# A change to a kernel

A Trainium2 kernel in raw Bass. Each change is traced through the code before it is run; then its result is given, and at the end why.

## The inputs

From the reference program:

~~~python
D_MODEL = 1024
BATCH = 1
SEQ = 256
DEPTH = 1
CHUNK = 64
EPS = 1e-6
GLA_HEADS = 4
GLA_DK = 64
GLA_DV = 128
GLA_GATE_RANK = 16
GLA_GATE_TAU = 16.0
GLA_GATE_BIAS_INIT = 2.0
ATT_HEADS = 8
ATT_DH = 64
N_BACK_CHUNKS = 8
BAND_CHUNKS = N_BACK_CHUNKS + 1
REL_CLIP = 256
MASK_VALUE = -1e30
N_EXPERTS = 32
TOP_K = 4
D_FF = D_MODEL
SWIGLU_ALPHA = 1.702
SWIGLU_LIMIT = 7.0
MOE_BLOCK = 256
GLA_QK_W = GLA_HEADS * GLA_DK
GLA_V_W = GLA_HEADS * GLA_DV
ATT_W = ATT_HEADS * ATT_DH
MIX_W = GLA_V_W + ATT_W
IN_SIZES = (GLA_QK_W, GLA_QK_W, GLA_V_W, GLA_GATE_RANK, GLA_V_W, ATT_W, ATT_W, ATT_W)
IN_W = sum(IN_SIZES)
IN_SPLITS = [int(s) for s in np.cumsum(IN_SIZES)[:-1]]
kernel_name = "hybrid_gla_bandattn_moe_block"
_drawn_inputs = setup_inputs
def setup_inputs(seed: int = 0) -> dict:
    key = jax.random.key(seed)
    ks = jax.random.split(key, 17)
    f32 = jnp.float32
    L, D = DEPTH, D_MODEL
    nrm = lambda k, shape, s: jax.random.normal(k, shape, f32) * s
    return {
        "x": nrm(ks[0], (BATCH, SEQ, D), 1.0),
        "norm1_g": 1.0 + nrm(ks[1], (L, D), 0.02),
        "w_in": nrm(ks[2], (L, D, IN_W), D ** -0.5),
        "gla_gate_up": nrm(ks[3], (L, GLA_GATE_RANK, GLA_QK_W), GLA_GATE_RANK ** -0.5),
        "gla_gate_bias": GLA_GATE_BIAS_INIT + nrm(ks[4], (L, GLA_QK_W), 0.1),
        "gla_norm_g": 1.0 + nrm(ks[5], (L, GLA_DV), 0.02),
        "q_norm_g": 1.0 + nrm(ks[6], (L, ATT_DH), 0.02),
        "k_norm_g": 1.0 + nrm(ks[7], (L, ATT_DH), 0.02),
        "rel_bias": nrm(ks[8], (L, ATT_HEADS, 2 * REL_CLIP + 1), 0.3),
        "w_out": nrm(ks[9], (L, MIX_W, D), MIX_W ** -0.5),
        "norm2_g": 1.0 + nrm(ks[10], (L, D), 0.02),
        "router_w": nrm(ks[11], (L, D, N_EXPERTS), D ** -0.5),
        "router_b": nrm(ks[12], (L, N_EXPERTS), 0.01),
        "moe_w_in": nrm(ks[13], (L, N_EXPERTS, D, 2 * D_FF), D ** -0.5),
        "moe_b_in": nrm(ks[14], (L, N_EXPERTS, 2 * D_FF), 0.01),
        "moe_w_out": nrm(ks[15], (L, N_EXPERTS, D_FF, D), D_FF ** -0.5),
        "moe_b_out": nrm(ks[16], (L, N_EXPERTS, D), 0.01),
    }
def setup_inputs(seed=0):
    import zlib
    import numpy as np
    out = dict(_drawn_inputs(seed))
    spreads = {}
    factors = {'q_norm_g': 3.012,
     'k_norm_g': 8.0,
     'moe_b_in': 8.0,
     'moe_b_out': 8.0,
     'gla_norm_g': 2.912,
     'router_b': 2.815}
    for name, (base, spread) in spreads.items():
        noise = np.random.default_rng([zlib.crc32(name.encode()), seed]).standard_normal(out[name].shape)
        drawn = base * np.exp(spread * noise) if base else spread * noise
        out[name] = __import__('jax').numpy.asarray(drawn.astype(out[name].dtype))
    for name, factor in factors.items():
        out[name] = (out[name] * factor).astype(out[name].dtype)
    return out
~~~

## The kernel

This version passes the check below. Parts that the changes do not touch are left out, as marked.

~~~python
import math
from contextlib import ExitStack
import concourse.bass as bass
from concourse import mybir
P = 128
D = 1024
S = 256
T = S // P
CHUNK = 64
NCH = S // CHUNK
KD = D // P
EPS = 1e-6
# ... lines 13 to 16 left out
NE, TOPK, F = 32, 4, 1024
ALPHA, LIMIT = 1.702, 7.0
SIG_LIMIT = 1.0 / (1.0 + math.exp(-ALPHA * LIMIT))
GROUP = 512
UNITS = 4
# ... lines 22 to 24 left out
PLACE = {g: i for i, g in enumerate(ORDER)}
GROUP_COL = (1552, 2064, 2576, 0, 512, 1040)
LR_COL = 1024
SLOTS = 64
ROUNDS = S // SLOTS
PAIRS = 2
EPI = 2 * PAIRS
ITERS = NE // EPI
SPARE_F = 2048
ROWS_IN, ROWS_OUT = 2, 4
# ... lines 35 to 50 left out
AX = mybir.AxisListType.X
def build(nc, x, norm1_g, w_in, gla_gate_up, gla_gate_bias, gla_norm_g, q_norm_g, k_norm_g,
          rel_bias, w_out, norm2_g, router_w, router_b, moe_w_in, moe_b_in, moe_w_out,
          moe_b_out, out):
    with ExitStack() as ctx:
        def sb(name, shape, dt=F32):
            return ctx.enter_context(nc.sbuf_tensor(name, shape, dt))
# ... lines 58 to 61 left out
                mixes = mix_parts[:, :]
        with nc.sbuf_tensor("split_parts", [P, 5 * SPARE_F], F32R) as split_parts:
            parts = split_parts[:, :]
        ring = sb("ring", [P, RING, CHUNK_F])
        acc = sb("acc", [P, T, D])
        area = sb("area", [P, 15104])
        bias_parts = sb("bias_parts", [P, 3 * D], BF16)
        ident = sb("ident", [P, P])
        later = sb("later", [P, P])
        earlier = sb("earlier", [P, P], BF16)
        ones16 = sb("ones16", [P, P], BF16)
        four_idents = sb("four_idents", [P, NE])
# ... lines 74 to 80 stand in the diff
        gains = sb("gains", [P, 19 + KD])
        w_router = sb("w_router", [P, KD, NE])
        b_router = sb("b_router", [P, NE])
        stat = sb("stat", [P, 128])
        gates = sb("gates", [P, T, NE])
        mask = sb("mask", [P, T, NE], BF16)
# ... lines 87 to 93 stand in the diff
        def part(base, off, *dims):
            n = 1
            for d in dims:
                n *= d
            v = base[:, off:off + n]
            if len(dims) == 1:
                return v
            names = "abc"[:len(dims)]
            return v.rearrange("p (%s) -> p %s" % (" ".join(names), " ".join(names)),
                               **{c: d for c, d in zip(names, dims)})
        def split_part(off, *dims):
            return part(parts, off, *dims)
# ... lines 106 to 146 left out
        extra = [part(area, at, CHUNK_F) for at in (0, 9216)]
# ... lines 148 to 150 left out
        x1 = part(area, 4096, 2, T, GROUP)
        x1T = part(area, 7168, KD, S)
# ... lines 153 to 158 left out
        pick = [part(area, 13632 + 256 * i, T, P) for i in range(PAIRS)]
        pick_gated = [part(area, 6144 + 256 * i, T, P) for i in range(PAIRS)]
        bias_pick = [part(area, 14400 + 64 * i, 64).bitcast(BF16) for i in range(PAIRS)]
        onehot = part(area, 14528, T * TOPK, NE)
        gated_hot = part(area, 14784, T * TOPK, NE)
        route_tmp = part(area, 15040, T, NE)
        bank = [ctx.enter_context(nc.psum_tensor(f"bank{i}", [P, 512], F32)) for i in range(8)]
# ... lines 166 to 205 left out
        x1T_psum, x1T_act, x1T_dve, logit_psum, top_ready, top_expd = map(
            sem, ("x1T_psum", "x1T_act", "x1T_dve", "logit_psum", "top_ready", "top_expd"))
        mask_ready, rank_psum, count_psum, slots_ready, flags_ready = map(
            sem, ("mask_ready", "rank_psum", "count_psum", "slots_ready", "flags_ready"))
        gated_ready, bias_pick_ready = map(sem, ("gated_ready", "bias_pick_ready"))
        chunks_used, route_ready, pack_psum, pack_ready, hidden_psum = map(
            sem, ("chunks_used", "route_ready", "pack_psum", "pack_ready", "hidden_psum"))
# ... lines 213 to 225 left out
        def flag_column(quad, rnd):
            return (rnd - 1) * ITERS + quad
        def all_rounds(eng, run, last=None, more=None):
# ... lines 229 to 233 left out
            with eng.If(eng.value_load(flags[0:1, 24:25], min_val=0, max_val=1) != 0):
# ... lines 235 to 238 left out
                for rnd in range(1, ROUNDS):
                    with eng.Fori(0, ITERS) as quad:
                        col = eng.snap(quad + (rnd - 1) * ITERS)
                        flag = eng.value_load(flags[0:1, bass.ds(col, 1)], min_val=0, max_val=1)
                        with eng.If(flag != 0):
                            it = eng.snap(done, min_val=ITERS, max_val=ITERS * ROUNDS)
                            run(it, quad, rnd)
# ... lines 246 to 258 left out
        def _(sp):
# ... lines 260 to 265 left out
            def fill(buf, full, quad, c, piece=None):
                job, r = divmod(c, JOB_CHUNKS)
                if r < IN_CHUNKS:
                    k, e = divmod(r, 2)
                    rows = slice(k * ROWS_IN * P, (k + 1) * ROWS_IN * P)
                    src = moe_w_in[0, bass.ds(quad * EPI + 2 * job + e, 1), rows, :]
                    src = src.rearrange("a (p b) f -> p a (b f)", b=ROWS_IN)
                else:
                    k, e = divmod(r - IN_CHUNKS, 2)
                    rows = slice(k * ROWS_OUT * P, (k + 1) * ROWS_OUT * P)
                    src = moe_w_out[0, bass.ds(quad * EPI + 2 * job + e, 1), rows, :]
# ... lines 277 to 282 left out
            def fill_ring(slot, quad, c):
                fill(ring[:, slot, :], ring_full[slot], quad, c)
            def fill_piece(slot, quad, c, i):
                fill(ring[:, slot, :], ring_full[slot] if i == PIECES[c] - 1 else piece_full[c][i], quad, c, i)
# ... lines 287 to 307 left out
            sp.dma_start(b_router[:, :], bass.AP(router_b.tensor, router_b.offset, [[0, P], [1, NE]]))\
# ... lines 309 to 355 left out
            def run(it, quad, rnd):
                first = static(it, 0)
                for c in range(RING if first else 0, ITER_CHUNKS):
                    if first and FIRST_EXTRA + RING <= c < 2 * RING:
                        continue
                    if static(it, ITERS - 1) and c in PIECES:
                        if c % 2 == 0:
                            sp.wait_ge(chunks_used, it * ITER_CHUNKS + c - RING + 2)
                            for i in range(PIECES[c]):
                                fill_piece(c % RING, quad, c, i)
                                fill_piece((c + 1) % RING, quad, c + 1, i)
                        continue
                    sp.wait_ge(chunks_used, it * ITER_CHUNKS + c - RING + 1)
                    fill_ring(c % RING, quad, c)
# ... lines 370 to 384 left out
        def _(pool):
            steps = [0]
            def step(ins):
                steps[0] += 1
                ins.then_inc(pool_step, 1)
                pool.wait_ge(pool_step, steps[0])
            step(pool.memset(ident[:, :], 0.0))
            step(pool.memset(eps[:, :], EPS))
            pool.affine_select(out=ident[:, :], in_=ident[:, :], compare_op=ALU.not_equal, fill=1.0,
                               base=0, pattern=[[-1, P]], channel_multiplier=1).then_inc(ident_ready, 1)
            pool.wait_ge(ident_ready, 1)
            step(pool.memset(ones[:, :], 1.0))
            step(pool.memset(w_lr, 0.0))
            pool.memset(gate_up, 0.0).then_inc(pads_ready, 1)
            step(pool.memset(chunk_of[:, :], 0.0))
            step(pool.memset(state[:, :, :, :], 0.0))
            step(pool.memset(chunk_of[0:64, 0:1], 1.0))
            step(pool.memset(chunk_of[64:128, 1:2], 1.0))
            step(pool.affine_select(out=later[:, :], in_=ones[:, :], compare_op=ALU.is_gt, fill=0.0,
                                    base=0, pattern=[[-1, P]], channel_multiplier=1))
            step(pool.affine_select(out=area[:, o:o + P], in_=ones[:, :], compare_op=ALU.is_gt, fill=0.0,
                                    base=0, pattern=[[1, P]], channel_multiplier=-1))
            step(pool.tensor_copy(earlier[:, :], area[:, o:o + P]))
            step(pool.tensor_copy(ones16[:, :], ones[:, :]))
# ... lines 409 to 415 stand in the diff
            step(pool.iota(pair_first[:, :], [[2, NE // 2]], base=0, channel_multiplier=0,
                           allow_small_or_imprecise_dtypes=True))
            for i in range(3):
                step(pool.iota(expert_diff[32 * i:32 * i + 32, :], [[-1, 2], [0, 64]], base=0,
                               channel_multiplier=1, allow_small_or_imprecise_dtypes=True))
            step(pool.memset(expert_diff[96:128, :], -5.0))
            pool.memset(bias_parts[96:128, :], 0.0).then_inc(consts_ready, 1)
            pool.wait_ge(bias_in, 48)
            pool.tensor_scalar(bias_raw[32:64, :], bias_raw[32:64, :], 1.0, None, ALU.add).then_inc(bias_one, 1)
        @block.scalar
        def _(act):
            act.dma_start(params[0:8, :], norm1_g[0].rearrange("(k p) -> k p", p=P)).then_inc(g1_in, 16)
            units = [0]
            def high_parts(count):
                for n in range(units[0], units[0] + count):
                    at, i = divmod(n, UNITS)
                    g = ORDER[at]
                    act.wait_ge(w_in_full[g] if at else w_first_full[i], 16)
                    if n >= SPLITS:
                        act.wait_ge(units_used, n - SPLITS + 1)
                    act.activation(w_high[n % SPLITS], w_buf[g][:, 2 * i:2 * i + 2, :], ACT.Copy)\
                        .then_inc(w_high_ready, 1)
                units[0] += count
            def hT_high_part(n):
                half, t = divmod(n, 2)
                act.wait_ge(hT_written, n + 1)
                act.activation(hT_high[:, 4 * half:4 * half + 4, t * P:(t + 1) * P],
                               hT[:, 4 * half:4 * half + 4, t * P:(t + 1) * P], ACT.Copy)\
                    .then_inc(hT_high_ready, 1)
            def sum_of_squares(t):
                act.wait_ge(x_in[t], 16)
                act.activation(x_squares[:, t, :], acc[:, t, :], ACT.Square, accum_out=stat[:, t:t + 1])\
                    .then_inc(sq1, 1)
            def project_out(g):
                at = PLACE[g]
                act.wait_ge(units_used, UNITS * (at + 1))
                for t in range(T):
                    act.activation(proj[:, t, g * GROUP:(g + 1) * GROUP], bank[4 + 2 * (at % 2) + t][:, :],
                                   ACT.Copy, scale=stat[:, t:t + 1]).then_inc(proj_ready, 1)
# ... lines 455 to 461 left out
            def roots(g):
                act.wait_ge(qk_summed, 2 * g + 2)
                act.activation(stat[:, 32 + 16 * g:48 + 16 * g], stat[:, 64 + 16 * g:80 + 16 * g], ACT.Sqrt,
                               bias=eps[:, 0:1], scale=1.0 / ADH).then_inc(qk_root, 1)
            def turned(n):
# ... lines 467 to 469 left out
                act.activation(dst[:, 2 * (n % 2):2 * (n % 2) + 2, :],
                               bank[(2, 3, 0, 1)[n]][:, :].rearrange("p (a b) -> p a b", a=2), ACT.Copy,
                               scale=gains[:, gain:gain + 1]).then_inc(qkT_ready, 1)
            def exps(t, heads):
                act.wait_ge(max_ready, t + 1)
                for h in heads:
                    ins = act.activation(scores[t][:, h, :], scores[t][:, h, :], ACT.Exp,
                                         bias=stat[:, 8 + 8 * t + h:9 + 8 * t + h],
                                         accum_out=stat[:, 96 + 8 * t + h:97 + 8 * t + h])
                    if h == AH - 1:
                        ins.then_inc(exp_ready, 1)
            def probs_turned(n):
                act.wait_ge(probT_psum, n + 1)
                dst = probT[0][:, 4 * (n % 2):4 * (n % 2) + 4, P * (n // 2):P * (n // 2) + P]
                act.activation(dst, bank[4 + n % 2][:, :].rearrange("p (a b) -> p a b", a=4), ACT.Copy)\
                    .then_inc(probT_ready, 1)
            mix_units = [0]
            def mix_high_parts(count):
                for u in range(mix_units[0], mix_units[0] + count):
                    if u >= SPLITS:
                        act.wait_ge(mix_units_used, u - SPLITS + 1)
                    act.activation(mix_high[u % SPLITS], mix_weights(u), ACT.Copy).then_inc(mix_high_ready, 1)
                mix_units[0] += count
            def heads_mixed(n):
                act.wait_ge(att_psum, n + 1)
                act.activation(mixT_high[:, 4 + 2 * n:6 + 2 * n, :], bank[n][:, :].rearrange("p (a b) -> p a b", a=2),
                               ACT.Copy).then_inc(att_ready, 1)
# ... lines 497 to 507 left out
            act.activation(stat[:, 2:4], stat[:, 0:2], ACT.Sqrt, bias=eps[:, 0:1], scale=1.0 / D).then_inc(root1, 1)
# ... lines 509 to 513 left out
            act.activation(lrT, bank[0][:, 0:S], ACT.Copy).then_inc(lr_ready, 1)
# ... lines 515 to 524 left out
            act.activation(bias_staged[2][0:96, :], bias_raw[0:96, :], ACT.Copy).then_inc(bias_high, 1)
# ... lines 526 to 532 left out
            act.activation(bias_staged[1][0:96, :], bias_raw[0:96, :], ACT.Copy).then_inc(bias_mid, 1)
# ... lines 534 to 546 left out
            act.activation(gla_qT, bank[2][:, :].rearrange("p (a b) -> p a b", a=2), ACT.Copy,
# ... lines 548 to 552 left out
            act.activation(stat[:, 24:32], bank[5][:, 0:8], ACT.Exp, scale=1.0 / GTAU).then_inc(rev_exp, 1)
# ... lines 554 to 588 left out
            act.activation(stat[:, 120:128], stat[:, 112:120], ACT.Sqrt, bias=eps[:, 0:1], scale=1.0 / GDV)\
# ... lines 590 to 593 left out
            for n in range(2):
                act.wait_ge(glaT_psum, n + 1)
                act.activation(mixT_high[:, 2 * n:2 * n + 2, :], bank[4 + n][:, :].rearrange("p (a b) -> p a b", a=2),
                               ACT.Copy, scale=gains[:, GN:GN + 1]).then_inc(glaT_ready, 1)
            mix_high_parts(2)
            def squares_of_x1(dh, t, into):
                act.wait_ge(x1_ready, 2 * dh + t + 1)
                act.activation(squares2[2 * dh + t], x1[:, dh, t, :], ACT.Square, accum_out=into).then_inc(sq2, 1)
            def x1_turned(n, t):
                act.wait_ge(x1T_psum, n)
                half = (n - 1) // 2
                act.activation(x1T[:, 4 * half:4 * half + 4, t * P:(t + 1) * P],
                               bank[2 + 2 * t + half][:, :].rearrange("p (a b) -> p a b", a=4), ACT.Copy).then_inc(x1T_act, 1)
            act.wait_ge(gla_low_ready, 2)
            for t in range(T):
                squares_of_x1(0, t, stat[:, 32 + t:33 + t])
            for t in range(T):
# ... lines 611 to 616 stand in the diff
            for t in range(T):
                act.activation(stat[:, 38 + t:39 + t], stat[:, 34 + t:35 + t], ACT.Sqrt, bias=stat[:, 36 + t:37 + t],
                               scale=1.0 / D).then_inc(root2, 1)
            act.wait_ge(top_ready, 1)
            for t in range(T):
                act.activation(top_exp[:, t, :], top_val[:, t, 0:TOPK], ACT.Exp, bias=stat[:, 4 + t:5 + t])\
                    .then_inc(top_expd, 1)
            def run(it, quad, rnd):
                for a in range(PAIRS):
                    j = it * PAIRS + a
                    for hf in range(2):
                        act.wait_ge(hidden_psum, 4 * j + 2 * hf + 1)
                        act.activation(sig[:, hf, :], bank[hf][:, :], ACT.Sigmoid, scale=ALPHA)\
                            .then_inc(sig_ready, 1)
                    for hf in range(2):
                        act.wait_ge(hiddenT_psum, 2 * j + hf + 1)
                        act.activation(actT[:, 4 * hf:4 * hf + 4, :],
                                       bank[4 + hf][:, :].rearrange("p (a b) -> p a b", a=4), ACT.Copy)\
                            .then_inc(hiddenT_ready, 1)
                        if hf == 0:
                            act.wait_ge(gatherT_psum, j + 1)
                            act.activation(gatherT, bank[0][:, 0:S], ACT.Copy).then_inc(gatherT_ready, 1)
                    for dh in range(2):
                        act.wait_ge(y_psum, 2 * j + dh + 1)
                        act.activation(y_sb[:, dh, :], bank[6 + dh][:, :], ACT.Copy).then_inc(y_ready, 1)
            all_rounds(act, run)
        @block.vector
        def _(dve):
            steps = [0]
            def step(ins):
                steps[0] += 1
                ins.then_inc(vec_step, 1)
                dve.wait_ge(vec_step, steps[0])
# ... lines 650 to 653 left out
            def low_parts(count):
                for n in range(units[0], units[0] + count):
                    at, i = divmod(n, UNITS)
                    g = ORDER[at]
# ... lines 658 to 662 left out
            def hT_quarter(n):
                half, t = divmod(n, 2)
                dve.wait_ge(hT_psum, n + 1)
                g = gains[:, G1 + 4 * half:G1 + 4 * half + 4].unsqueeze(2)
                dve.tensor_tensor(hT[:, 4 * half:4 * half + 4, t * P:(t + 1) * P],
                                  bank[2 * t + half][:, :].rearrange("p (c s) -> p c s", c=4),
                                  g.to_broadcast([P, 4, P]), ALU.mult).then_inc(hT_written, 1)
            def hT_low_part(n):
                half, t = divmod(n, 2)
                dve.wait_ge(hT_high_ready, n + 1)
                at = slice(4 * half, 4 * half + 4), slice(t * P, (t + 1) * P)
                dve.tensor_tensor(hT_low[:, at[0], at[1]], hT[:, at[0], at[1]], hT_high[:, at[0], at[1]],
                                  ALU.subtract).then_inc(hT_low_ready, 1)
            def sums(g):
                for t in range(T):
                    dve.wait_ge(qk_squared, 2 * g + t + 1)
                    dve.tensor_reduce(stat[:, 64 + 16 * g + 8 * t:72 + 16 * g + 8 * t],
                                      square[:, t * GROUP:(t + 1) * GROUP].rearrange("p (h d) -> p h d", h=AH),
                                      AX, ALU.add).then_inc(qk_summed, 1)
            def normalise(g):
                dve.wait_ge(qk_root, g + 1)
                r = stat[:, 32 + 16 * g:48 + 16 * g]
                step(dve.reciprocal(r, r))
                for t in range(T):
                    v = proj[:, t, g * GROUP:(g + 1) * GROUP].rearrange("p (h d) -> p h d", h=AH)
                    rs = stat[:, 32 + 16 * g + 8 * t:40 + 16 * g + 8 * t].unsqueeze(2)
                    dve.tensor_tensor(v, v, rs.to_broadcast([P, AH, ADH]), ALU.mult).then_inc(qk_normed, 1)
            def add_bias(t):
                if t == 0:
                    for b in range(2):
                        dve.wait_ge(score_psum, b + 1)
                        dve.scalar_tensor_tensor(scores[0][:, b::2, :], bank[b][:, :].rearrange("p (a k) -> p a k", a=4),
                                                 ADH ** -0.5, rel[0][:, b::2, ::-1], ALU.mult, ALU.add)\
                            .then_inc(score_ready, 1)
                else:
                    for n in range(4):
                        b, half = n % 2, n // 2
                        dve.wait_ge(score_psum, 3 + n)
                        dve.scalar_tensor_tensor(scores[1][:, 4 * half + b:4 * half + b + 3:2, :],
                                                 bank[n][:, :].rearrange("p (a k) -> p a k", a=2),
                                                 ADH ** -0.5, rel[1][:, 4 * half + b:4 * half + b + 3:2, ::-1],
                                                 ALU.mult, ALU.add).then_inc(score_ready, 1)
            def maxima(t):
                dve.wait_ge(score_ready, (2, 6)[t])
                m = stat[:, 8 + 8 * t:16 + 8 * t]
                step(dve.tensor_reduce(m, scores[t], AX, ALU.max))
                dve.tensor_scalar(m, m, -1.0, None, ALU.mult).then_inc(max_ready, 1)
            def scale_probs(t):
                dve.wait_ge(exp_ready, t + 1)
                r = stat[:, 96 + 8 * t:104 + 8 * t]
                step(dve.reciprocal(r, r))
                dve.tensor_tensor(scores[t], scores[t], r.unsqueeze(2).to_broadcast([P, AH, P * (t + 1)]), ALU.mult)\
# ... lines 715 to 734 left out
            dve.reciprocal(stat[:, 0:2], stat[:, 2:4]).then_inc(rstd1, 1)
# ... lines 736 to 747 left out
            for t in range(T):
                ins = dve.scalar_tensor_tensor(z[:, t, :], bank[1][:, t * S:(t + 1) * S], stat[:, t:t + 1], gate_bias,
                                               ALU.mult, ALU.add)
# ... lines 751 to 765 left out
            dve.tensor_tensor(w_router[:, :, :], w_router[:, :, :],
                              gains[:, G2:G2 + KD].unsqueeze(2).to_broadcast([P, KD, NE]), ALU.mult)\
# ... lines 768 to 773 left out
            for t in range(T):
                step(dve.memset(rel[t][0:CHUNK, :, 0:CHUNK], MASK_VALUE))
# ... lines 776 to 784 left out
            dve.tensor_tensor(k_dec, proj[:, :, GQK * GROUP + 256:GQK * GROUP + 512], decay_tok, ALU.mult)\
# ... lines 786 to 791 left out
            for n in range(NCH):
                t, c = divmod(n, 2)
                ub = bank[2 * c + t]
                for pr in range(2):
                    for b in range(2):
# ... lines 797 to 800 left out
                        else:
                            ins = dve.scalar_tensor_tensor(state[rows, n, pr, cols], state[rows, n - 1, pr, cols],
                                                           stat[rows, 24 + 4 * pr + n:25 + 4 * pr + n], u,
                                                           ALU.mult, ALU.add)
# ... lines 805 to 820 left out
            dve.tensor_tensor(out_gate, out_gate, proj[:, :, 5 * GROUP:6 * GROUP], ALU.mult).then_inc(gate_applied, 1)
            heads_low(1)
            mix_low_parts(1)
            for t in range(T):
                dve.wait_ge(gla_squared, t + 1)
                dve.tensor_reduce(stat[:, 112 + 4 * t:116 + 4 * t],
                                  square[:, t * GROUP:(t + 1) * GROUP].rearrange("p (h d) -> p h d", h=GH),
                                  AX, ALU.add).then_inc(gla_summed, 1)
            dve.wait_ge(gla_root, 1)
            step(dve.reciprocal(stat[:, 120:128], stat[:, 120:128]))
            mix_low_parts(1)
            dve.wait_ge(gate_applied, 1)
            for t in range(T):
                for h in range(GH):
                    cols = slice(h * GDV, (h + 1) * GDV)
                    ins = dve.scalar_tensor_tensor(gla_o[:, t, cols], bank[2 + t][:, cols],
                                                   stat[:, 120 + 4 * t + h:121 + 4 * t + h],
                                                   out_gate[:, t, cols], ALU.mult, ALU.mult)
                ins.then_inc(gla_normed, 1)
            mix_low_parts(2)
            for n in range(2):
                dve.wait_ge(glaT_ready, n + 1)
                dve.scalar_tensor_tensor(mixT_low[:, 2 * n:2 * n + 2, :],
                                         bank[4 + n][:, :].rearrange("p (a b) -> p a b", a=2), gains[:, GN:GN + 1],
                                         mixT_high[:, 2 * n:2 * n + 2, :], ALU.mult, ALU.subtract).then_inc(gla_low_ready, 1)
            mix_low_parts(3)
            def residual(dh, t):
                dve.wait_ge(mix_psum, 2 if dh == 0 else 3 + t)
                dve.tensor_tensor(x1[:, dh, t, :], bank[(6, 7, 0, 1)[2 * t + dh]][:, :],
                                  acc[:, t, dh * GROUP:(dh + 1) * GROUP], ALU.add).then_inc(x1_ready, 1)
            def choose():
                dve.wait_ge(logit_psum, 1)
                for t in range(T):
                    ins = dve.scalar_tensor_tensor(route_tmp[:, t, :], bank[7][:, t * NE:(t + 1) * NE], stat[:, t:t + 1],
                                                   b_router[:, :], ALU.mult, ALU.add)
                step(ins)
                for t in range(T):
                    ins = dve.max(top_val[:, t, :], route_tmp[:, t, :])
                step(ins)
# ... lines 860 to 872 stand in the diff
                dve.tensor_scalar(bias_pick[a], expert_diff[:, :], pair_first[:, bass.ds(quad * PAIRS + a, 1)], None,
                                  ALU.is_equal).then_inc(bias_pick_ready, 1)
            for t in range(T):
                residual(0, t)
            dve.wait_ge(sq2, 2)
            dve.tensor_scalar(stat[:, 36:38], stat[:, 32:34], 1.0 / D, EPS, ALU.mult, ALU.add).then_inc(sq2_bias, 1)
            pick_biases(0, 0)
# ... lines 880 to 893 stand in the diff
            def later_slots():
                for r in range(1, ROUNDS):
                    ins = dve.tensor_scalar(slot_of[:, :, r, :], slot_of[:, :, 0, :], -1.0 * SLOTS * r, None, ALU.add)
                step(ins)
            def find_rounds():
                dve.wait_ge(count_psum, 1)
                step(dve.tensor_reduce(counts[0:1, 32:40], bank[5][0:1, 0:NE].rearrange("p (q e) -> p q e", e=EPI),
                                       AX, ALU.max))
                for r in range(1, ROUNDS):
                    dve.tensor_scalar(flags[0:1, flag_column(0, r):flag_column(0, r) + ITERS], counts[0:1, 32:40],
                                      float(SLOTS * r), None, ALU.is_gt)
                step(dve.tensor_reduce(counts[0:1, 40:41], counts[0:1, 32:40], AX, ALU.max))
                dve.tensor_scalar(flags[0:1, 24:25], counts[0:1, 40:41], float(SLOTS), None, ALU.is_gt)\
                    .then_inc(flags_ready, 1)
            def spread_gates():
                dve.wait_ge(top_expd, 2)
                step(dve.tensor_reduce(stat[:, 4:6], top_exp[:, :, :], AX, ALU.add))
                step(dve.reciprocal(stat[:, 4:6], stat[:, 4:6]))
                step(dve.tensor_tensor(top_exp[:, :, :], top_exp[:, :, :],
                                       stat[:, 4:6].unsqueeze(2).to_broadcast([P, T, TOPK]), ALU.mult))
                for t in range(T):
                    ins = dve.tensor_tensor(gated_hot[:, TOPK * t:TOPK * (t + 1), :], onehot[:, TOPK * t:TOPK * (t + 1), :],
                                            top_exp[:, t, :].unsqueeze(2).to_broadcast([P, TOPK, NE]), ALU.mult)
                step(ins)
                for t in range(T):
                    ins = dve.tensor_reduce(gates[:, t, :], gated_hot[:, TOPK * t:TOPK * (t + 1), :].rearrange("p k e -> p e k"),
                                      AX, ALU.add)
                step(ins)
            def route(j, a, quad, rnd, gated):
                for e in range(2):
                    for t in range(T):
                        n = quad * EPI + 2 * a + e
                        at = slot_of[:, t, rnd, bass.ds(n, 1)]
                        if gated:
                            ins = dve.tensor_scalar(pick_gated[a][:, t, e * SLOTS:(e + 1) * SLOTS], slot_iota[:, :],
                                                    at, gates[:, t, bass.ds(n, 1)], ALU.is_equal, ALU.mult)
                        else:
                            ins = dve.tensor_scalar(pick[a][:, t, e * SLOTS:(e + 1) * SLOTS], slot_iota[:, :],
                                                    at, stat[:, t:t + 1], ALU.is_equal, ALU.mult)
                ins.then_inc(gated_ready if gated else route_ready, 1)
            def packed(j, a):
                for n in range(2):
                    dve.wait_ge(pack_psum, 2 * j + n + 1)
                    g = gains[:, G2ROW + 4 * n:G2ROW + 4 * n + 4].unsqueeze(2)
                    dve.tensor_tensor(xeT[a][:, 4 * n:4 * n + 4, :], bank[6 + n][:, :].rearrange("p (c s) -> p c s", c=4),
                                      g.to_broadcast([P, 4, P]), ALU.mult).then_inc(pack_ready, 1)
            def hidden(j):
                for hf in range(2):
# ... lines 942 to 946 left out
                    dve.scalar_tensor_tensor(sig[:, hf, :], sig[:, hf, :], SIG_LIMIT, lin_c[:, hf, :], ALU.min, ALU.mult)\
                        .then_inc(gate_ready, 1)
                    dve.wait_ge(gate_ready, 2 * j + hf + 1)
                    dve.scalar_tensor_tensor(act_t[:, hf, :], bank[hf][:, :], LIMIT, sig[:, hf, :], ALU.min, ALU.mult)\
                        .then_inc(hidden_ready, 1)
            def combine(j):
                for n in range(4):
                    dh, t = divmod(n, 2)
                    if n:
                        dve.wait_ge(comb_psum, 3 * j + n)
                    else:
                        dve.wait_ge(chunks_used, JOB_CHUNKS * (j + 1))
                    v = acc[:, t, dh * GROUP:(dh + 1) * GROUP]
                    so_far = x1[:, dh, t, :] if static(j, 0) else v
                    dve.tensor_tensor(v, bank[4 + n][:, :], so_far, ALU.add).then_inc(comb_added, 1)
            def run(it, quad, rnd):
                j = it * PAIRS
                first = static(it, 0)
# ... lines 965 to 971 stand in the diff
                    packed(0, 0)
                    spread_gates()
                    find_rounds()
                route(j + 1, 1, quad, rnd, False)
                route(j, 0, quad, rnd, True)
                route(j + 1, 1, quad, rnd, True)
                if not first:
                    packed(j, 0)
                hidden(j)
                packed(j + 1, 1)
                combine(j)
# ... lines 983 to 991 left out
        def _(pe):
            def keep_warm(count):
                for n in range(count):
                    pe.matmul(bank[7][:, 0:P], ident[:, :], ident[:, :], start=True, stop=True)
            pe.wait_ge(ident_ready, 1)
            pe.wait_ge(g1_in, 16)
            pe.transpose(bank[6][:, 0:KD], params[0:KD, :], ident[0:KD, 0:KD]).then_inc(g1_turned, 1)
            keep_warm(3)
            for half in range(2):
                for t in range(T):
                    pe.wait_ge(x_in[t], 16)
                    for k in range(4 * half, 4 * half + 4):
                        ins = pe.transpose(bank[2 * t + half][:, (k % 4) * P:(k % 4 + 1) * P],
                                           acc[:, t, k * P:(k + 1) * P], ident[:, :])
                    ins.then_inc(hT_psum, 1)
            keep_warm(4)
            def project(g, between):
                at = PLACE[g]
                if at >= 2:
                    pe.wait_ge(proj_ready, 2 * (at - 1))
                for i in range(UNITS):
                    n = at * UNITS + i
                    pe.wait_ge(w_low_ready, n + 1)
                    high, low = w_high[n % SPLITS], w_low[n % SPLITS]
                    for t in range(T):
                        if at == 0:
                            pe.wait_ge(hT_low_ready, 2 * (i // 2) + t + 1)
                        for kk in range(2):
                            k = 2 * i + kk
                            for h, w in ((hT_high, high), (hT_high, low), (hT_low, high)):
                                ins = pe.matmul(bank[4 + 2 * (at % 2) + t][:, :], h[:, k, t * P:(t + 1) * P], w[:, kk, :],
# ... lines 1023 to 1035 left out
            def turn_params():
                pe.wait_ge(params_in, 16 * 7)
                pe.transpose(bank[2][:, 0:19], params[0:19, :], ident[0:19, 0:19])
                for b in range(ROWS_IN):
                    ins = pe.transpose(bank[3][:, b:KD:ROWS_IN], row_gains[:, b::ROWS_IN], ident[32:36, 32:36])
# ... lines 1041 to 1046 left out
            def turn(g, banks):
# ... lines 1048 to 1052 left out
                for pr in range(4):
                    for t in range(T):
                        ins = pe.transpose(bank[banks[pr // 2]][:, (pr % 2) * S + t * P:(pr % 2) * S + (t + 1) * P],
                                           proj[:, t, g * GROUP + pr * P:g * GROUP + (pr + 1) * P], ident[:, :])
                    if pr % 2:
                        ins.then_inc(qkT_psum, 1)
            def turn_gla_q():
                pe.wait_ge(proj_ready, 2 * PLACE[GQK] + 2)
                pe.wait_ge(qkT_ready, 2)
                for pr in range(2):
                    for t in range(T):
                        c = GQK * GROUP + pr * P
                        ins = pe.transpose(bank[2][:, pr * S + t * P:pr * S + (t + 1) * P], proj[:, t, c:c + P], ident[:, :])
# ... lines 1066 to 1077 left out
            def score(t):
# ... lines 1079 to 1084 left out
                for half in range(1 if t == 0 else 2):
                    width = 4 if t == 0 else 2
                    for i in range(width):
                        pr = half * width + i
                        for b in range(2):
                            rows = slice(64 * b, 64 * b + 64)
                            ins = pe.matmul(bank[2 * half + b][:, i * keys:(i + 1) * keys],
# ... lines 1092 to 1108 left out
            def turn_probs(t, kt, banks):
                for h in range(AH):
                    ins = pe.transpose(bank[banks[h // 4]][:, (h % 4) * P:(h % 4 + 1) * P],
                                       scores[t][:, h, kt * P:(kt + 1) * P], ident[:, :])
# ... lines 1113 to 1140 left out
            pe.wait_ge(probT_dve, 2)
            for pr in range(4):
                for b in range(2):
                    h = 2 * pr + b
                    o_ = bank[pr // 2][64 * b:64 * b + 64, (pr % 2) * S:(pr % 2) * S + S]
                    vc = AV * GROUP + h * ADH
                    pe.matmul(o_, proj[:, 0, vc:vc + ADH], probT[0][:, h, :], start=True, stop=False)
                    ins = pe.matmul(o_[:, P:S], proj[:, 1, vc:vc + ADH], probT[1][:, h, :], start=False, stop=True)
                if pr % 2:
                    ins.then_inc(att_psum, 1)
            def hidden_bias(j, a, first):
                pe.wait_ge(bias_pick_ready, j + 1)
# ... lines 1153 to 1159 stand in the diff
                for n in range(4):
                    pe.matmul(bank[n][:, :], bias_pick[a], bias_parts[:, n * GROUP:(n + 1) * GROUP],
                              start=True, stop=False, skip_group_check=True)
            def mix(count):
                for u in range(mix_units[0], mix_units[0] + count):
                    pair, dh = MIX_UNITS[u]
                    pe.wait_ge(mix_low_ready, u + 1)
                    if u < 4:
                        pe.wait_ge(att_low_ready, 1 if u == 0 else 2)
                    else:
                        pe.wait_ge(gla_low_ready, pair + 1)
                    high, low = mix_high[u % SPLITS], mix_low[u % SPLITS]
                    for t in range(T):
                        for kk in range(2):
                            k = 2 * pair + kk
                            for m, w in ((mixT_high, high), (mixT_high, low), (mixT_low, high)):
                                ins = pe.matmul(bank[(6, 7, 0, 1)[2 * t + dh]][:, :], m[:, k, t * P:(t + 1) * P], w[:, kk, :],
                                                start=(k == 4 and m is mixT_high and w is high),
                                                stop=(k == 3 and m is mixT_low))
                        if pair == 1 and t == 0:
                            ins.then_inc(mix_psum, 1)
                    ins.then_inc(mix_psum if pair == 1 else mix_units_used, 1)
                mix_units[0] += count
# ... lines 1183 to 1190 stand in the diff
                    k = 4 * half + i
                    ins = pe.matmul(bank[6][32 * i:32 * i + 32, 0:S], w_router[:, k, :], x1T[:, k, :],
                                    start=(half == 0), stop=(half == 1), skip_group_check=True)
                if half:
                    ins.then_inc(logitT_psum, 1)
            mix_units = [0]
            pe.wait_ge(proj_ready, 12)
            mix(3)
            pe.wait_ge(gla_normed, 2)
            for h in range(GH):
                for t in range(T):
                    ins = pe.transpose(bank[4 + h // 2][:, (h % 2) * S + t * P:(h % 2) * S + (t + 1) * P],
                                       gla_o[:, t, h * GDV:(h + 1) * GDV], ident[:, :])
                if h % 2:
                    ins.then_inc(glaT_psum, 1)
            mix(4)
            pe.wait_ge(gla_low_ready, 2)
            turn_x1(0, 0)
            turn_x1(1, 0)
            mix(1)
            pe.wait_ge(router_scaled, 1)
            pe.wait_ge(x1T_act, 2)
# ... lines 1213 to 1219 stand in the diff
                    pe.matmul(bank[6][:, 0:P], ident[:, :], ident[:, :], start=True, stop=True)
            logits(1)
            pe.wait_ge(logitT_ready, 1)
            for t in range(T):
                ins = pe.matmul(bank[7][:, t * NE:(t + 1) * NE], logits_T[:, t * P:(t + 1) * P], four_idents[:, :],
                                start=True, stop=True)
            ins.then_inc(logit_psum, 1)
            hidden_bias(0, 0, True)
            keep_idle_warm(7)
            pe.wait_ge(mask_ready, 1)
            pe.matmul(bank[4][:, 0:NE], earlier[:, :], mask[:, 0, :], start=True, stop=True)
            pe.matmul(bank[4][:, NE:2 * NE], ones16[:, :], mask[:, 0, :], start=True, stop=False)
            pe.matmul(bank[4][:, NE:2 * NE], earlier[:, :], mask[:, 1, :], start=False, stop=True).then_inc(rank_psum, 1)
            pe.matmul(bank[5][0:1, 0:NE], ones16[:, 0:1], mask[:, 0, :], start=True, stop=False)
            pe.matmul(bank[5][0:1, 0:NE], ones16[:, 0:1], mask[:, 1, :], start=False, stop=True).then_inc(count_psum, 1)
            keep_idle_warm(6)
            def pack(j, a, first):
                pe.wait_ge(route_ready, j + 1)
                if not first and a == 0:
                    pe.wait_ge(comb_added, 4 * j)
                for c in range(KD):
                    rows, b = divmod(c, ROWS_IN)
                    at = (rows % 2) * ROWS_IN * P + b
                    for t in range(T):
                        ins = pe.matmul(bank[6 + c // 4][:, (c % 4) * P:(c % 4 + 1) * P],
                                        x1[:, rows // 2, t, at:at + ROWS_IN * P - 1:ROWS_IN], pick[a][:, t, :],
# ... lines 1246 to 1250 left out
            def chunk(c, first):
                return extra[c - FIRST_EXTRA] if first and FIRST_EXTRA <= c < RING else ring[:, c % RING, :]
# ... lines 1253 to 1261 left out
            def arrived(it, c, first):
                if first and FIRST_EXTRA <= c < RING:
# ... lines 1264 to 1267 left out
            def up(it, j, a, first):
                if first:
# ... lines 1270 to 1272 left out
                for k in range(KD):
# ... lines 1274 to 1279 left out
                    for n in (0, 2, 1, 3):
                        for e in range(2):
                            f = b * 2 * F + n * GROUP
                            ins = pe.matmul(bank[n][64 * e:64 * e + 64, :], xeT[a][:, k, 64 * e:64 * e + 64],
                                            chunk(c + e, first)[:, f:f + GROUP],
# ... lines 1285 to 1289 left out
            def turn(j, a, hf):
                pe.wait_ge(hidden_ready, 2 * j + hf + 1)
                for i in range(4):
                    ins = pe.transpose(bank[4 + hf][:, i * P:(i + 1) * P], act_t[:, hf, i::ROWS_OUT], ident[:, :])
# ... lines 1294 to 1296 left out
            def turn_gates(j, a):
                pe.wait_ge(gated_ready, j + 1)
                for t in range(T):
                    ins = pe.transpose(bank[0][:, t * P:(t + 1) * P], pick_gated[a][:, t, :], ident[:, :])
# ... lines 1301 to 1309 left out
            def down(it, j, a, first):
# ... lines 1311 to 1340 left out
            def run(it, quad, rnd):
                first = static(it, 0)
                j = it * PAIRS
                if not first:
                    pack(j, 0, False)
                up(it, j, 0, first)
                pack(j + 1, 1, False)
                if not first:
# ... lines 1349 to 1352 left out
                down(it, j, 0, first)
# ... lines 1354 to 1381 left out
~~~

## The check

Each version is built for the chip and then run in the instruction-level simulator with its race detector on. The run must end, and the outputs must be finite and agree with the reference within bounds. A version can fail by a data race, a semaphore race, a deadlock, NaN or inf, wrong values, a read of memory that it has not written, or a refusal by the build. The simulator fills memory that was never written with NaN and refuses most reads of bytes that still belong to an earlier tile. The race detector takes semaphore waits and drains, with what follows from them, as order. Queue order serves between TensorE's matmuls and transposes, except in the row-tile case below; on another engine it does not order a compute instruction's write after an earlier compute instruction's read, whatever the distance. It also counts as data races, when nothing orders them, two engines on one PSUM bank and 32-partition quadrant, reads included; two matmuls from different row tiles of one tiling mode into one bank and quadrant; and two Pool instructions in which different Q7 cores both read or both write the same 16 partitions, the cores being counted from each operand's start partition. A wait on an engine's compute instruction covers its earlier compute instructions. Most reads of SBUF or PSUM bytes last written under another tensor's name are refused, padding included.

## Change 1, to the kernel above

~~~diff
--- before.py
+++ after.py
@@ -74,7 +74,8 @@
         ones = sb("ones", [P, P])
         chunk_of = sb("chunk_of", [P, 2])
         eps = sb("eps", [P, 1])
-        slot_iota = sb("slot_iota", [P, SLOTS])
+        slot_count = sb("slot_count", [P, SLOTS + 1])
+        slot_iota = slot_count[:, 1:]
         expert_iota = sb("expert_iota", [P, NE])
         expert_diff = sb("expert_diff", [P, P])
         pair_first = sb("pair_first", [P, NE // 2])
@@ -87,7 +88,7 @@
         slot_of = sb("slot_of", [P, T, ROUNDS, NE])
         top_val = sb("top_val", [P, T, 8])
         top_idx = sb("top_idx", [P, T, 8], U32)
-        top_idx_f = sb("top_idx_f", [P, T, 8])
+        first_scale = sb("first_scale", [P, T, 2])
         top_exp = sb("top_exp", [P, T, TOPK])
         counts = sb("counts", [1, 64])
         flags = sb("flags", [1, 32], I32)
@@ -409,7 +410,7 @@
             for i in range(4):
                 step(pool.tensor_copy(four_idents[32 * i:32 * i + 32, :], ident[32 * i:32 * i + 32, 32 * i:32 * i + 32]))
             step(pool.memset(later[64:128, 0:64], 0.0))
-            step(pool.iota(slot_iota[:, :], [[1, SLOTS]], base=1, channel_multiplier=0,
+            step(pool.iota(slot_count[:, :], [[1, SLOTS + 1]], base=0, channel_multiplier=0,
                            allow_small_or_imprecise_dtypes=True))
             step(pool.iota(expert_iota[:, :], [[1, NE]], base=0, channel_multiplier=0,
                            allow_small_or_imprecise_dtypes=True))
@@ -611,6 +612,9 @@
                 x1_turned(t + 1, t)
             squares_of_x1(1, 0, stat[:, 34:35])
             x1_turned(3, 0)
+            act.wait_ge(x1T_psum, 4)
+            act.activation(x1T[:, 6:8, P:S], bank[0][:, 0:256].rearrange("p (a b) -> p a b", a=2), ACT.Copy)\
+                .then_inc(x1T_act, 1)
             squares_of_x1(1, 1, stat[:, 35:36])
             act.wait_ge(sq2, 4)
             act.wait_ge(sq2_bias, 1)
@@ -860,13 +864,14 @@
                 for t in range(T):
                     ins = dve.max_index(top_idx[:, t, :], top_val[:, t, :], route_tmp[:, t, :])
                 step(ins)
-                step(dve.tensor_copy(top_idx_f[:, :, :], top_idx[:, :, :]))
                 step(dve.tensor_tensor(onehot.rearrange("p (t k) e -> p t k e", t=T),
                                        expert_iota[:, :].unsqueeze(1).unsqueeze(1).to_broadcast([P, T, TOPK, NE]),
-                                       top_idx_f[:, :, 0:TOPK].unsqueeze(3).to_broadcast([P, T, TOPK, NE]),
+                                       top_idx[:, :, 0:TOPK].unsqueeze(3).to_broadcast([P, T, TOPK, NE]),
                                        ALU.is_equal))
-                dve.tensor_reduce(mask[:, :, :], onehot.rearrange("p (t k) e -> p t e k", t=T), AX, ALU.max)\
-                    .then_inc(mask_ready, 1)
+                hot = onehot.rearrange("p (t k) e -> p t k e", t=T)
+                two = gated_hot[:, 0:T * 2, :].rearrange("p (t k) e -> p t k e", t=T)
+                step(dve.tensor_tensor(two, hot[:, :, 0:2, :], hot[:, :, 2:4, :], ALU.max))
+                dve.tensor_tensor(mask[:, :, :], two[:, :, 0, :], two[:, :, 1, :], ALU.max).then_inc(mask_ready, 1)
                 dve.tensor_scalar(stat[:, 4:6], top_val[:, :, 0:1].rearrange("p t o -> p (t o)"), -1.0, None, ALU.mult)\
                     .then_inc(top_ready, 1)
             def pick_biases(a, quad):
@@ -880,14 +885,26 @@
             for t in range(T):
                 residual(1, t)
             dve.wait_ge(x1T_psum, 4)
-            dve.tensor_copy(x1T[:, 4:8, P:S], bank[5][:, :].rearrange("p (a b) -> p a b", a=4)).then_inc(x1T_dve, 1)
+            dve.tensor_copy(x1T[:, 4:6, P:S], bank[5][:, 0:256].rearrange("p (a b) -> p a b", a=2)).then_inc(x1T_dve, 1)
             dve.wait_ge(root2, 2)
             dve.reciprocal(stat[:, 0:2], stat[:, 38:40]).then_inc(rstd2, 1)
             dve.wait_ge(logitT_psum, 1)
             dve.tensor_copy(logits_T, bank[6][:, 0:S]).then_inc(logitT_ready, 1)
             dve.wait_ge(rstd2, 1)
             choose()
-            dve.wait_ge(rank_psum, 1)
+            def route_first():
+                dve.wait_ge(mask_ready, 1)
+                step(dve.tensor_tensor(first_scale[:, :, :], mask[:, :, 0:2],
+                                       stat[:, 0:2].unsqueeze(2).to_broadcast([P, T, 2]), ALU.mult))
+                at = pick[0].rearrange("p t (e s) -> p t e s", e=2)
+                rank = bank[4][:, 0:T * NE].rearrange("p (t e) -> p t e", t=T)[:, :, 0:2]
+                dve.wait_ge(rank_psum, 1)
+                step(dve.tensor_tensor(at, rank.unsqueeze(3).to_broadcast([P, T, 2, SLOTS]),
+                                       slot_count[:, 0:SLOTS].unsqueeze(1).unsqueeze(1).to_broadcast([P, T, 2, SLOTS]),
+                                       ALU.is_equal))
+                dve.tensor_tensor(at, at, first_scale[:, :, :].unsqueeze(3).to_broadcast([P, T, 2, SLOTS]), ALU.mult)\
+                    .then_inc(route_ready, 1)
+            route_first()
             dve.scalar_tensor_tensor(slot_of[:, :, 0, :], bank[4][:, 0:T * NE].rearrange("p (t e) -> p t e", t=T), 1.0,
                                      mask[:, :, :], ALU.add, ALU.mult).then_inc(slots_ready, 1)
             dve.wait_ge(slots_ready, 1)
@@ -965,7 +982,8 @@
                 if not first:
                     dve.wait_ge(comb_psum, 3 * j)
                     pick_biases(0, quad)
-                route(j, 0, quad, rnd, False)
+                if not first:
+                    route(j, 0, quad, rnd, False)
                 pick_biases(1, quad)
                 if first:
                     later_slots()
@@ -1153,7 +1171,7 @@
                 if first:
                     pe.wait_ge(bias_placed, 16 * 9)
                     pe.wait_ge(x1_ready, 4)
-                    pe.wait_ge(x1T_act, 3)
+                    pe.wait_ge(x1T_act, 4)
                 else:
                     pe.wait_ge(hidden_ready, 2 * j)
                     pe.wait_ge(gatherT_ready, j)
@@ -1183,8 +1201,9 @@
             def turn_x1(t, half):
                 pe.wait_ge(x1_ready, 2 * half + t + 1)
                 for k in range(4):
-                    ins = pe.transpose(bank[2 + 2 * t + half][:, k * P:(k + 1) * P],
-                                       x1[:, half, t, k * P:(k + 1) * P], ident[:, :])
+                    into = bank[0][:, (k - 2) * P:(k - 1) * P] if t and half and k > 1 else \
+                        bank[2 + 2 * t + half][:, k * P:(k + 1) * P]
+                    ins = pe.transpose(into, x1[:, half, t, k * P:(k + 1) * P], ident[:, :])
                 ins.then_inc(x1T_psum, 1)
             def logits(half):
                 for i in range(4):
@@ -1213,7 +1232,7 @@
             logits(0)
             turn_x1(0, 1)
             turn_x1(1, 1)
-            pe.wait_ge(x1T_act, 3)
+            pe.wait_ge(x1T_act, 4)
             pe.wait_ge(x1T_dve, 1)
             def keep_idle_warm(count):
                 for n in range(count):
~~~

### Trace

**Step 1. Hunks in order.**
- Allocations: `slot_count` [P, 65] replaces `slot_iota`, now the view `slot_count[:, 1:]`. `first_scale` [P, 2, 2] replaces `top_idx_f` [P, 2, 8].
- Pool: the iota fills 65 columns from base 0.
- ACT: a fourth `x1T_act` copy, bank 0 columns 0:256 into `x1T[:, 6:8, P:S]`.
- `choose`: `top_idx` (U32) is compared directly. The mask comes from two `ALU.max` operations through `two`, in `gated_hot`.
- DVE: the bank 5 copy shrinks to 256 columns. `route_first` builds `pick[0]` from bank 4 and increments `route_ready`.
- DVE `run`: `route(j, 0, ...)` is skipped when first.
- PE: `hidden_bias` waits for `x1T_act` 4. `turn_x1(1, 1)` sends k = 2, 3 to bank 0. The wait before `logits(1)` is 4.

**Step 2. Space and the view.** `slot_count` grows by 4 bytes and `first_scale` takes 16 where 64 stood, so growth is nil apart from padding. The view starts at byte 4, a multiple of the fp32 element size. Columns 1 to 64 hold 1 to 64, the values of the old iota. The Pool `step` chain ends at `consts_ready`, and the old DVE reads of `expert_iota` and `slot_iota` depended on the same chain. The DVE wait on it is in lines left out, and `expert_diff`, filled later in that chain, is already read by `pick_biases(0, 0)`, ahead of `route_first`.

**Step 3. Is bank 0 free for the transposes?** Its former content is the mix result for t=1, dh=0, by `(6, 7, 0, 1)[2 * t + dh]`. Its reader is `residual(0, 1)`, the second `x1_ready` increment. `turn_x1(1, 1)` opens with `pe.wait_ge(x1_ready, 4)`, so that read is over. For k=2 the columns are 0:128, for k=3 128:256; k=0 and 1 stay in bank 5 columns 0:256. For the other three calls the condition `t and half and k > 1` is false and the banks 2, 4 and 3 are as before.

**Step 4. Bank 0 and bank 5 readers.** ACT waits for `x1T_psum` 4 and reads bank 0; DVE waits for the same value and reads bank 5. The banks differ, so the two engines may overlap. PE then stops at `x1T_act` 4 and `x1T_dve` 1 before `logits(1)`. The next printed bank 0 write is `hidden_bias(0, 0, True)`, which follows. The ACT increments are `x1_turned(1, 0)`, `x1_turned(2, 1)`, `x1_turned(3, 0)`, then the new one: 1, 2, 3, 4. `logits(0)` still waits for 2, which covers half 0.

**Step 5. Are all x1T bytes written, in the right place?** Blocks 4:8 of t=0 come from bank 3. Blocks 4:6 of t=1 come from DVE and 6:8 from ACT; k=2, 3 of half 1 are blocks 6 and 7. Both sides are [128, 2, 128]. The ACT write needs older users of those bytes gone: `x1T_psum` 4 follows `x1_ready` 4, so it follows the DVE work before it and PE's mixing. The old DVE write was released by that same event.

**Step 6. Could the new ACT wait close a cycle?** PE reaches its fourth `x1T_psum` after `x1_ready` 4. DVE's residuals of half 1 follow `sq2` 2, which comes from ACT's half 0 squares, ahead of the new wait. PE also needs `x1T_act` 2 before `logits(0)`, again earlier on ACT. `sq2` 4 comes after the new copy, and DVE's `root2` wait comes after its own bank 5 copy. The graph has no cycle.

**Step 7. The U32 operand.** The comparison takes fp32 `expert_iota` and uint32 `top_idx`, giving fp32. The Trainium skill's VectorE page says that computation is FP32 inside, with integers converted and exact below 2^24. Indices are at most 31. The pattern is [P, 2, 4, 32], three free dimensions, as before. `top_idx` was written under its own name by `max_index`, followed by `step(ins)`.

**Step 8. The mask by maxima.** `hot` is [P, 2, 4, 32]; `hot[:, :, 0:2, :]` and `hot[:, :, 2:4, :]` are [P, 2, 2, 32]. `two` covers area 14784 to 14912, outside `onehot` (14528 to 14784) and `route_tmp` (from 15040). Its producer is stepped before the mask operation reads it. Both reductions give the maximum over all four choices, so the 0/1 mask is unchanged. Is there a write-after-read when `spread_gates` rewrites `gated_hot`? DVE waits for `mask_ready` 1 in `route_first`, and that increment is on the reader.

Could another engine still use 14784 to 14912 from an earlier phase? `extra[1]` ends at 9216 + 4096 = 13312, with chunks of 2 × 2048 or 4 × 1024 elements. `bias_pick` ends at 14528. The homes of `logits_T` and `squares2` are in lines left out; their last uses precede `logit_psum` and `root2`, both awaited before this write.

**Step 9. Operands and order of `route_first`.** `first_scale` reads bf16 mask columns 0:2 after the `mask_ready` wait, and `stat[:, 0:2]` after the `rstd2` wait. The first product is stepped. The comparison has one PSUM input, bank 4, and one SBUF input, within the page's rule against two PSUM tensor inputs. All shapes are [P, 2, 2, 64]. The comparison is stepped before the in-place multiply reads `at`.

**Step 10. Are the values equal?** Before, slot = (rank + 1) × mask was compared with 1 to 64 and scaled by `stat[:, t]`. A selected token of rank 0 hit column 0, and rank 63 hit column 63. Now rank is compared with 0 to 63 and multiplied by mask × stat: rank 0 hits column 0, rank 37 column 37, rank 63 column 63, and rank 64 none. An unselected token may match but gets scale 0. The `(e s)` split with s=64 puts expert 1 in columns 64:128, as `e * SLOTS` did. Quad 0, a=0 means experts 0 and 1, matching `[:, :, 0:2]`.

**Step 11. The early release.** `route_ready` reaches 1 before `slot_of` reads bank 4. Does PE then write bank 4? `pack` writes banks 6 and 7, and `up` writes banks 0 to 3. Bank 4 is next written by `turn`, after `hidden_ready` 1, which DVE gives in `hidden(0)` after its `slots_ready` wait; that covers the read. Bank 7's logits were consumed by a stepped operation in `choose`. Bank 5's count matmuls run beside a bank 4 read, a different bank. Some PE lines around the first `up` are left out.

**Step 12. Counting `route_ready`.** `route_first` gives 1 and `route(1, 1, ...)` gives 2. In it=1, j=2 gives 3 and j=3 gives 4, matching `j + 1`; at it=7, j=14 and 15 give 15 and 16. Skipping when `first` is exact for the first trip. `pick[0]` is rewritten in the next trip after `comb_psum` 3 × 2, later than `pack(0, 0)`.

**Step 13. Weighing.** No fault was met. The riskiest new access is PE's write into bank 0 for the last transposes, closed before by `pe.wait_ge(x1_ready, 4)` and after by `pe.wait_ge(x1T_act, 4)`. Next is the early `route_ready`, closed by `hidden_ready` ahead of `turn`. What remains is the left-out placement of earlier buffers in `area` and the builder's treatment of the mixed uint32 comparison. The forecast is a pass.

Verdict before the run: it passes the check (chance of passing: 85 in 100).

### Result

The version passed the check. It also gave the right result on a Trainium2 chip.

## Why change 1 passed

A near version failed with a data race:

~~~text
PsumBankConflict: PSUM bank conflict (core 0): Activation READ(bank5) and the earlier DVE READ(bank5) both use PSUM bank 5, partitions 0-31, and nothing orders them: the earlier instruction is DVE instruction #118 and engine Activation is only synchronized with DVE instructions through #117.
Prior Instruction I-2052 : DVE TensorCopy wait:S[x1T_psum]>=4 out=[dt.float32@area_set+8320:[[15104, 128], [256, 2], [1, 128]]] in=[dt.float32@bank5_set:[[512, 128], [1, 256]]]  update:S[x1T_dve]++1
[cut]
~~~

From that version to this one:

~~~diff
--- before.py
+++ after.py
@@ -614,5 +614,5 @@
             x1_turned(3, 0)
             act.wait_ge(x1T_psum, 4)
-            act.activation(x1T[:, 6:8, P:S], bank[5][:, 256:512].rearrange("p (a b) -> p a b", a=2), ACT.Copy)\
+            act.activation(x1T[:, 6:8, P:S], bank[0][:, 0:256].rearrange("p (a b) -> p a b", a=2), ACT.Copy)\
                 .then_inc(x1T_act, 1)
             squares_of_x1(1, 1, stat[:, 35:36])
@@ -1172,5 +1172,5 @@
                     pe.wait_ge(bias_placed, 16 * 9)
                     pe.wait_ge(x1_ready, 4)
-                    pe.wait_ge(x1T_act, 3)
+                    pe.wait_ge(x1T_act, 4)
                 else:
                     pe.wait_ge(hidden_ready, 2 * j)
@@ -1202,6 +1202,7 @@
                 pe.wait_ge(x1_ready, 2 * half + t + 1)
                 for k in range(4):
-                    ins = pe.transpose(bank[2 + 2 * t + half][:, k * P:(k + 1) * P],
-                                       x1[:, half, t, k * P:(k + 1) * P], ident[:, :])
+                    into = bank[0][:, (k - 2) * P:(k - 1) * P] if t and half and k > 1 else \
+                        bank[2 + 2 * t + half][:, k * P:(k + 1) * P]
+                    ins = pe.transpose(into, x1[:, half, t, k * P:(k + 1) * P], ident[:, :])
                 ins.then_inc(x1T_psum, 1)
             def logits(half):
~~~

The easiest place to break was the split of the last x1 transposes between two engines. ACT and DVE both wait only for `x1T_psum` 4, so nothing orders their two copies. In the near version ACT read `bank[5][:, 256:512]` while DVE read `bank[5][:, 0:256]`. The message names that pair: an Activation READ and a DVE READ (I-2052, waiting for `x1T_psum` >= 4) on bank 5, partitions 0-31. Disjoint columns do not help. The rule is in the message and on the Trainium skill's PSUM page: two engines on one bank and 32-partition quadrant conflict, reads included.

Here `into = bank[0][:, (k - 2) * P:(k - 1) * P] if t and half and k > 1` sends k = 2 and 3 of `turn_x1(1, 1)` to bank 0, columns 0:256, and ACT reads those. DVE keeps bank 5.

Bank 0 is free by then. Its mix sum for t=1, dh=0 was read by `residual(0, 1)`, the second `x1_ready` increment, and `turn_x1` first waits for `2 * half + t + 1`, which is 4. Before `logits(1)` PE waits for `x1T_act` 4 and `x1T_dve` 1, so ACT has read bank 0 before the next printed write to it.

The trace in hindsight. The forecast was right. Steps 3 and 4 decided it: the two copies may overlap because their banks differ, and `x1_ready` 4 frees bank 0 beforehand. Steps 2, 8 and 11 rested partly on left-out lines: the DVE wait for the constants, the homes of `logits_T` and `squares2`, and PE code around the first `up`. The pass shows no fault there in the simulator, and the chip run gave the right result with the uint32 `top_idx` beside fp32 `expert_iota` and with the earlier placements in `area`.

To carry over. When one PSUM evacuation is split between ScalarE and VectorE behind the same semaphore value, check that the halves lie in different banks or quadrants, since disjoint columns of one bank still conflict. For the bank borrowed, check its last reader before and its next writer after.
